# A change to a kernel

A Trainium2 kernel in raw Bass. Each change is traced through the code before it is run; then its result is given, and at the end why.

## The inputs

From the reference program:

~~~python
D_MODEL = 1024
BATCH = 1
SEQ = 512
DEPTH = 2
N_META = 16
MLA_HEADS = 8
Q_LORA = 384
KV_LORA = 256
QK_NOPE = 64
QK_ROPE = 32
V_HEAD = 64
ROPE_THETA = 10000.0
Q_BLOCK = 128
HG_HEADS = 4
HG_KDIM = 128
HG_VDIM = 128
HG_CHUNK = 64
D_FF = 2816
EPS = 1e-6
NEG_BIG = -1e30
F_MIN = 1e-20
MLA_WIDTH = MLA_HEADS * V_HEAD
HG_FWIDTH = HG_HEADS * HG_KDIM
HG_WIDTH = HG_HEADS * HG_VDIM
IN_SPLITS = (Q_LORA, KV_LORA, QK_ROPE, HG_FWIDTH, HG_FWIDTH, HG_WIDTH, HG_WIDTH, D_MODEL, D_MODEL)
D_IN = sum(IN_SPLITS)
DEPTH_2 = 1
SSM_WIDTH = D_MODEL // 2
SSM_GROUP = 16
SSM_GROUPS = SSM_WIDTH // SSM_GROUP
SSM_STATE = 64
N_HEADS = 8
HEAD_DIM = 64
ATTN_WIDTH = N_HEADS * HEAD_DIM
KV_DIM = HEAD_DIM
IDX_HEADS = 4
IDX_DIM = 64
INDEX_TOPK = 256
N_BRANCH = 2
D_FF_2 = -(-8 * D_MODEL // (3 * 256)) * 256
RMS_EPS = 1e-6
DT_MIN = 1e-3
DT_MAX = 1e-1
IN_SIZES = (SSM_WIDTH, ATTN_WIDTH, KV_DIM, KV_DIM, IDX_HEADS * IDX_DIM, IDX_DIM, IDX_HEADS, N_BRANCH * D_MODEL)
def setup_inputs(seed=0):
    out = dict(first_inputs(seed))
    for name, value in second_inputs(seed + 1).items():
        if name != "x":
            out[name + "_2"] = value
    return out
def setup_inputs(seed=0):
    import zlib
    import numpy as np
    out = dict(_drawn_inputs(seed))
    spreads = {}
    factors = {'ffn1_norm': 3.308,
     'mix_norm': 3.058,
     'q_norm': 8.0,
     'kv_norm': 8.0,
     'hg_lb_raw': 2.827,
     'hg_norm': 4.759,
     'ffn2_norm': 3.972,
     'norm1_g_2': 4.723,
     'A_re_2': 64.0,
     'A_im_2': 36.392,
     'log_dt_2': 36.976,
     'B_re_2': 51.296,
     'B_im_2': 51.168,
     'C_re_2': 51.352,
     'C_im_2': 51.816,
     'b_glu_2': 44.317,
     'q_norm_g_2': 8.0,
     'k_norm_g_2': 8.0,
     'idx_k_norm_g_2': 7.672,
     'norm2_g_2': 3.569}
    for name, (base, spread) in spreads.items():
        noise = np.random.default_rng([zlib.crc32(name.encode()), seed]).standard_normal(out[name].shape)
        drawn = base * np.exp(spread * noise) if base else spread * noise
        out[name] = __import__('jax').numpy.asarray(drawn.astype(out[name].dtype))
    for name, factor in factors.items():
        out[name] = (out[name] * factor).astype(out[name].dtype)
    return out
~~~

## The kernel

This version passes the check below. Parts that the changes do not touch are left out, as marked.

~~~python
from contextlib import ExitStack
import numpy as np
import concourse.bass as bass
from concourse import mybir
F32 = mybir.dt.float32
F32R = mybir.dt.float32r
I32 = mybir.dt.int32
ALU = mybir.AluOpType
ACT = mybir.ActivationFunctionType
AX = mybir.AxisListType.X
P = 128
D = 1024
KD = D // P
N_META, SEQ = 16, 512
T1 = N_META + SEQ
DEPTH = 2
EPS = 1e-6
HEADS = 8
NOPE, ROPE, VHEAD = 64, 32, 64
QLORA, KVLORA = 384, 256
KQ, KKV = QLORA // P, KVLORA // P
QK = NOPE + ROPE
HG = 4
# ... lines 24 to 26 left out
GRP, STATE, PCH = 32, 64, 16
# ... lines 28 to 37 left out
U_HG = U_UKV + 8
U_GATE = U_HG + 16
U_PROJ = U_GATE + 16
U_WO = U_PROJ + 16
U_F2 = U_WO + KD
LAYER = U_F2 + FFN_UNITS
assert LAYER % 4 == 0
# ... lines 45 to 54 left out
assert len(KT1) == LAYER
# ... lines 56 to 59 left out
TT1 = [(0, 16)] + [(16 + 128 * i, 128) for i in range(4)]
# ... lines 61 to 80 left out
class Seq:
    def __init__(self, eng, sem):
        self.eng, self.sem, self.base, self.count = eng, sem, 0, 0
    def __call__(self, ins):
        ins.then_inc(self.sem, 1)
        self.count += 1
        self.eng.wait_ge(self.sem, self.base + self.count)
def build(nc, a, out):
    with ExitStack() as ctx:
# ... lines 90 to 105 left out
        ah = at("ah", [P, KD, T1], F32R)
        al = at("al", [P, KD, T1], F32R)
        HK = at("HK", [P, HG, T1], F32, oa)
        HQ = at("HQ", [P, HG, T1], F32, oa + 4 * T1 * 4)
        HF = at("HF", [P, HG, T1], F32, oa + 8 * T1 * 4)
        HGT = at("HGT", [P, HG, T1], F32, oa + 12 * T1 * 4)
# ... lines 112 to 123 left out
        lbt = at("lbt", [P, 5, HG])
# ... lines 125 to 135 left out
        R = at("R", [P, 13120])
# ... lines 137 to 150 left out
        S = {n: ctx.enter_context(nc.semaphore(n)) for n in ("apart s5v_in gate_sig gates_in split_hi split_done gemm_done evacuated norm_act x_ready ss_done rms_done rstd_ok "
                  "silu_done a_done ahi_done a_ready sig_done m_done mhi_done m_ready consts_in params_in "
                  "dve_step act_step cur_ok rot_done rope_ready rope_copied vt_done vt_copied "
                  "hg_act s5_pre kd_ready lv_done merged_lv kq_ready kht_done kht_copied ds_done s_ready o_done o_evac "
                  "hgsq hgss hgrms yb_in ybhi yo_ready oth "
                  "u_perm u_out u_in s5_par tab_ok wt_done wt_copied mk_done mk_copied toep_in x_done z_ok zs_done st_ok "
                  "y_done y_sb y_out y_in gl_in gl_act gl_sig gl_hi gl_ready "
                  "n2_sq n2_ss n2_rms n2_inv n2_done f_var pool_step coef_ok rel_done is_done rel_used negm_ok stored").split()}
        uscr = nc.dram_tensor("u_scratch", [SEQ, CH, NCH], F32, kind="Internal").ap()
        yscr = nc.dram_tensor("y_scratch", [SEQ, CH, NCH], F32, kind="Internal").ap()
        gscr = nc.dram_tensor("gate_scratch", [2 * KD, P, T1], F32, kind="Internal").ap()
        def landed(l, k, i=0):
            return ((B2 // SPL + k // SPL if l is None else l * (LAYER // SPL) + k // SPL) + i + 1) * 16
        def U(l, k, i=0):
            return (B2 + k if l is None else l * LAYER + k) + i * 4
        def apart(eng):
            eng.sem_inc(S["apart"], 1)
        def halves(ap, th):
            return ap.rearrange("p (a t) -> p a t", a=2)
        def psum_pair(k, th):
            return pair[k % PAIRS][:, :, 0:th]
        def tm(i, n=T1):
# ... lines 173 to 178 stand in the diff
        TILES = KD + KQ + KKV + KD + KD
        qT = R[0:QK, 0:4224].rearrange("p (h t) -> p h t", h=HEADS)
        kT = R[0:QK, 4224:8448].rearrange("p (h t) -> p h t", h=HEADS)
        ckr = R[:, 4224:4224 + 5 * T1].rearrange("p (j t) -> p j t", j=5)
        vtok = R[:, 8448:11008].rearrange("p (c v) -> p c v", c=5)
        oT = R[:, 11008:13120].rearrange("p (j t) -> p j t", j=4)
        rstd_q = R[:, 11008:11008 + T1]
        rstd_kv = R[:, 11008 + T1:11008 + 2 * T1]
        vT = tmp[:, 0:4 * T1].rearrange("p (j t) -> p j t", j=4)
        vtok2 = R[:, 0:2560].rearrange("p (c v) -> p c v", c=5)
        attnT = R[:, 2560:3072].rearrange("p (h t) -> p h t", h=HG)
        Sst = R[:, 3072:3584].rearrange("p (h v) -> p h v", h=HG)
        kh = R[:, 3584:4096].rearrange("p (h t) -> p h t", h=HG)
        qt = R[:, 4096:4608].rearrange("p (h t) -> p h t", h=HG)
        qd = [tmp[:, i * 256:i * 256 + 256].rearrange("p (h t) -> p h t", h=HG) for i in range(2)]
        kd = [tmp[:, 1024 + i * 512:1536 + i * 512].rearrange("p (h t) -> p h t", h=HG) for i in range(2)]
        suf = tmp[:, 2048:2560].rearrange("p (h t) -> p h t", h=HG)
        khT = tmp[:, 2560:3072].rearrange("p (h k) -> p h k", h=HG)
# ... lines 197 to 210 left out
        WT = R[:, 9344:10368].rearrange("p (g r) -> p g r", g=8)
        TO = R[:, 10368:11392].rearrange("p (g r) -> p g r", g=8)
        MK = R[0:PCH, 11392:12416].rearrange("p (g r) -> p g r", g=8)
# ... lines 214 to 226 left out
        gates1 = gat[:, :].rearrange("p (m t) -> p m t", t=T1)
# ... lines 228 to 237 left out
        class Attn:
            def __init__(self, tt, name):
                self.tt, self.n = tt, len(tt) * HEADS
                self.sem = {}
                for s in "s_done max_done p_done pt_done pt_copied pv_done osb_ok".split():
# ... lines 243 to 245 left out
                for step in range(self.n):
                    i = step // HEADS
# ... lines 248 to 253 left out
        at1, at2 = Attn(TT1, "mla"), Attn(TT2, "dsa")
        def rounds_until(A, n):
            return A.last[n] + sum(1 for i in range(len(A.tt)) if HEADS * i + HEADS + 1 < n)
        def mask1(i, c0, c1):
            st, sz = TT1[i]
# ... lines 259 to 265 left out
        def _(sp):
            def load(l, k, src, kt, i=0):
                sp.wait_ge(S["gemm_done"], U(l, k, i) + 1)
                apart(sp)
# ... lines 270 to 293 left out
            with sp.Fori(0, DEPTH) as l:
# ... lines 295 to 302 left out
                h0 = QLORA + KVLORA + ROPE
# ... lines 304 to 306 left out
                tiles(l, U_GATE, a["w_in"], 2 * KD, KD, h0 + 2048)
                tiles(l, U_PROJ, a["w_proj_attn"], KD, 4)
                tiles(l, U_PROJ + KD, a["w_proj_rec"], KD, 4)
# ... lines 310 to 320 left out
        def _(pool):
            pool.sem_inc(S["gemm_done"], SPL)
            pool.sem_inc(S["evacuated"], PAIRS)
            def split(l, k, kt, i=0):
                n = kt * P
                pool.wait_ge(S["split_hi"], U(l, k, i) + 1)
                nc.gpsimd.tensor_tensor(wl[:, k % SPL, 0:n], raw[:, k % SPL, 0:n], wh[:, k % SPL, 0:n].bitcast(F32),
                                        ALU.subtract).then_inc(S["split_done"], 1)
            def run(l, k, kts, turns):
                with pool.Fori(0, turns) as i:
                    for j in range(4):
                        split(l, k + j, kts[j], i)
            def ffn(l, ub):
                k = ub
                for nf in SEGS:
                    run(l, k, [KD] * 4, nf // 2)
                    run(l, k + 2 * nf, [nf] * 4, KD // 4)
                    k += 2 * nf + KD
            with pool.Fori(0, DEPTH) as l:
                ffn(l, U_F1)
                for j in range(6):
                    split(l, U_C + j, KD)
                for j in range(6):
                    split(l, U_UQ + j, KQ)
# ... lines 345 to 351 stand in the diff
            split(None, U_IN2 + 12, KD)
            pstep = Seq(pool, S["pool_step"])
            def tables(b):
                for tab, na, nb, xr, xi, kn in ((WW[b % 2], 0, 1, Dr, Di, CH), (EE[b % 2], 2, 3, Cr, Ci, CH + 1)):
                    for g0, n in ((0, 8),) if kn == CH else ((0, 4), (4, 4)):
                        sh = [P, n, kn, PCH]
                        gs = slice(8 * b + g0, 8 * b + g0 + n)
                        part, t = tab[:, g0:g0 + n], bt[:, 0:n * kn * PCH].rearrange("p (g k c) -> p g k c", g=n, k=kn)
                        pstep(nc.gpsimd.tensor_tensor(t, PT[:, nb, gs, 0:kn].unsqueeze(3).broadcast_to(sh),
                                                      xi[:, gs, :].unsqueeze(2).broadcast_to(sh), ALU.mult))
                        pstep(nc.gpsimd.tensor_tensor(part, PT[:, na, gs, 0:kn].unsqueeze(3).broadcast_to(sh),
                                                      xr[:, gs, :].unsqueeze(2).broadcast_to(sh), ALU.mult))
                        add = nc.gpsimd.tensor_tensor(part, part, t, ALU.add)
                        if g0 + n == 8:
                            add.then_inc(S["tab_ok"], 1)
                            tabs[0] += 1
                            pool.wait_ge(S["tab_ok"], tabs[0])
                        else:
                            pstep(add)
                        yield
            tabs = [0]
            for g in range(6):
                split(None, U_GATE2 + g, KD)
            pool.wait_ge(S["coef_ok"], 1)
            first = tables(0)
            for g in (6, 7):
                split(None, U_GATE2 + g, KD)
# ... lines 379 to 381 left out
            for b in range(4):
                split(None, U_GATE2 + EARLY + 2 * b, KD)
                split(None, U_GATE2 + EARLY + 2 * b + 1, KD)
# ... lines 385 to 390 left out
            run(None, U_GLU, [4] * 4, 1)
            run(None, U_PROJ2, [4] * 4, 4)
            run(None, U_WO2, [KD] * 4, 2)
            ffn(None, U_F3)
        @block.tensor
        def _(pe):
# ... lines 397 to 412 left out
            def norm_sum(t, T, pa=aux45):
                pe.wait_ge(S["consts_in"], 16)
                pe.wait_ge(S["x_ready"], t)
                for h in range(2):
                    mm = nc.tensor.matmul(pa[:, h, 0:T // 2], ones, tm(SQA)[:, h * (T // 2):(h + 1) * (T // 2)],
                                          start=True, stop=True)
                mm.then_inc(S["ss_done"], 1)
            def ffn(l, ub, fi, x0, T, nrm):
                th = T // 2
                k, f0 = ub, 0
                for g, nf in enumerate(SEGS):
# ... lines 424 to 434 left out
                    with pe.Fori(0, KD // 4) as i:
                        for j in range(4):
                            gemm(l, k + j, nf, (ah, al), th, i,
# ... lines 438 to 440 left out
            def proj(l, ub, y, th, yr):
                with pe.Fori(0, KD // 4) as i:
                    for j in range(4):
                        gemm(l, ub + j, 4, y, th, i, ready=(lambda kk: (S["yo_ready"], yr + kk + 1)) if j == 0 else None)
# ... lines 445 to 449 left out
            def attention(A, base, lhs_q, rhs_k, v_of, mask_of, between=None):
                tt, sm = A.tt, A.sem
                ctr = {"r": 0}
                def scores(n):
                    i, h = divmod(n, HEADS)
# ... lines 455 to 457 left out
                    back = 1 if wide or (n >= 1 and tt[(n - 1) // HEADS][0] + 128 > 512) else 2
# ... lines 459 to 469 left out
                def round_free():
                    r = ctr["r"]
                    if r:
                        pe.wait_ge(sm["pt_copied"], base * (len(A.rounds) + len(tt)) + r)
                        apart(pe)
                    ctr["r"] += 1
                def turn(n):
                    i, h = divmod(n, HEADS)
                    st, sz = tt[i]
                    pe.wait_ge(sm["p_done"], base * A.n + n + 1)
                    apart(pe)
# ... lines 481 to 488 left out
                def values(n):
                    i, h = divmod(n, HEADS)
# ... lines 491 to 494 left out
                    if i == 0:
                        apart(pe)
# ... lines 497 to 509 left out
                for n in range(A.n):
# ... lines 511 to 517 left out
                    if n >= 2 and (n - 2) % HEADS == HEADS - 1:
                        turn_out((n - 2) // HEADS)
                values(A.n - 1)
                turn_out(len(tt) - 1)
            def v_turns(src, base):
                for i, (st, sz) in enumerate(TT1):
# ... lines 524 to 529 left out
            with pe.Fori(0, DEPTH) as l:
# ... lines 531 to 540 left out
                for j in range(4):
                    gemm(l, U_UQ + j, KQ, (ah, al), th, ready=(lambda kk: (S["x_ready"], xb + KD + kk + 1)) if j == 0 else None)
# ... lines 543 to 548 left out
                gemm(l, U_UQ + 4, KQ, (ah, al), th)
                gemm(l, U_UQ + 5, KQ, (ah, al), th)
                for j in range(8):
# ... lines 552 to 555 left out
                    gemm(l, U_UKV + j, KKV, (ah[:, KQ:KQ + KKV, :], al[:, KQ:KQ + KKV, :]), th,
# ... lines 557 to 562 left out
                pe.wait_ge(S["rope_copied"], 3 * l + 3)
                pe.wait_ge(S["vt_copied"], l * 10 + 5)
                attention(at1, l, lambda h, st, sz: qT[:, h, st:st + sz], lambda h, c0, c1: kT[:, h, c0:c1],
                          lambda x, kn, h: vtok[0:kn, x, h * 64:h * 64 + 64], mask1, hg_inputs)
                pe.wait_ge(S["evacuated"], U(l, U_GATE) + PAIRS)
                pe.wait_ge(at1.sem["pt_copied"], (l + 1) * (len(at1.rounds) + len(TT1)))
                v_turns(lambda j, st, sz: hgv[j][:, st:st + sz], l * 10 + 5)
                lv = 0
                for i, (st, sz) in enumerate(TT1):
                    nl = sz.bit_length()
                    for m in range(nl):
# ... lines 574 to 577 left out
                        for h in range(HG):
# ... lines 579 to 584 left out
                        if lv == 0 or lv >= 3 and lv % 2 == 1 and lv // 2 < 2 * KD:
                            gemm(l, U_GATE + lv // 2, KD, (xh, xl), th)
# ... lines 587 to 590 left out
                    if i >= 1:
                        pe.wait_ge(S["s_ready"], l * 5 + i)
                        pe.wait_ge(S["o_evac"], l * 5 + i)
                    for h in range(HG):
# ... lines 595 to 597 left out
                    for h in range(HG):
# ... lines 599 to 605 left out
                    for h in range(HG):
# ... lines 607 to 609 left out
                def hg_sum(h):
                    pe.wait_ge(S["hgsq"], l * HG + h + 1)
                    if h >= 2:
                        pe.wait_ge(S["hgrms"], l * HG + h - 1)
# ... lines 614 to 617 left out
                pe.wait_ge(S["s_ready"], l * 5 + 5)
                hg_sum(0)
                hg_sum(1)
                for h in range(HG):
                    for x in range(2):
                        gemm(l, U_PROJ + 2 * h + x, 4, (ah[:, 0:4, :], al[:, 0:4, :]), th,
                             ready=(lambda kk: (S["yo_ready"], l * 8 + kk + 1)) if h == x == 0 else None)
                        if x == 0 and 1 <= h < HG - 1:
                            hg_sum(h + 1)
                proj(l, U_PROJ + KD, (ah[:, 4:8, :], al[:, 4:8, :]), th, l * 8 + 4)
# ... lines 628 to 631 left out
            def norm2(j):
# ... lines 633 to 635 left out
                nc.tensor.matmul(bank[0], bd64, tm(SQ, SEQ), start=True, stop=True).then_inc(S["n2_ss"], 1)
# ... lines 637 to 708 left out
            def s5_out(n):
                if GLU_AT <= n < GLU_AT + 4:
                    gemm(None, U_GLU + n - GLU_AT, 4, (ah, al), th, ready=(lambda kk: (S["gl_ready"], kk + 1)) if n == GLU_AT else None)
                if PROJ_AT <= n < PROJ_AT + KD:
                    gemm(None, U_PROJ2 + n - PROJ_AT, 4, (ah[:, 4:8, :], al[:, 4:8, :]), th,
                         ready=(lambda kk: (S["yo_ready"], DEPTH * 8 + kk + 1)) if n == PROJ_AT else None)
# ... lines 715 to 718 left out
            proj(None, U_PROJ2 + KD, (ah[:, 0:4, :], al[:, 0:4, :]), th, DEPTH * 8 + 4)
# ... lines 720 to 722 left out
        def _(act):
# ... lines 724 to 728 left out
            def hi(l, k, i, n):
                act.wait_ge(raw_loaded[k % SPL], landed(l, k, i))
                nc.scalar.activation(wh[:, k % SPL, 0:n], raw[:, k % SPL, 0:n], ACT.Copy).then_inc(S["split_hi"], 1)
            def ahead(l, k, i=0, turns=1):
                kts = KT2 if l is None else KT1 + KT1[:AHEAD]
                if k + AHEAD < len(kts):
                    first = 0 if turns > 1 else 4 * i if isinstance(i, int) else 0
                    n = {kts[k + AHEAD + first + 4 * t] for t in range(turns)}
                    assert len(n) == 1
                    hi(l, k + AHEAD, i, P * n.pop())
            def prep(src, gain, hi, T, sq=SQ):
                nc.scalar.activation(tm(sq, T), src, ACT.Square)
                nc.scalar.activation(hi, src, ACT.Copy, scale=gain).then_inc(S["norm_act"], 1)
# ... lines 742 to 749 left out
            def ffn(l, ub, fi, T, nrm, gain, last):
                k, f0 = ub, 0
                for g, nf in enumerate(SEGS):
                    def turn(i, turns, k=k, f0=f0):
                        for j in range(2):
# ... lines 755 to 759 left out
                            nc.scalar.activation(ah[:, bass.ds(j + i * 2, 1), 0:T].rearrange("p o t -> p (o t)"), tm(A32, T),
                                                 ACT.Copy).then_inc(S["ahi_done"], 1)
# ... lines 762 to 791 left out
            def gates_back(l, ub, T, dst, sets):
                for x in range(2):
                    act.wait_ge(gate_stored[x], sets * (KD * 16) + KD * 16)
                act.wait_ge(S["gemm_done"], U(l, ub + 2 * KD) + SPL)
                act.dma_start(dst, gscr[:, :, 0:T].rearrange("m p t -> p m t")).then_inc(S["gates_in"], 16)
            def merged(l, ub, T, m0):
                for m in range(KD):
                    act.wait_ge(S["m_done"], m0 + m + 1)
                    nc.scalar.activation(mh[:, m, 0:T], tm(MB[m % 2], T), ACT.Copy).then_inc(S["mhi_done"], 1)
                    ahead(l, ub + m)
            def v_copies(dst, base):
                for i, (st, sz) in enumerate(TT1):
                    act.wait_ge(S["vt_done"], base + i + 1)
                    nc.scalar.activation(dst[0:sz, i, :], bank[2 + i % 2][0:sz, :], ACT.Copy).then_inc(S["vt_copied"], 1)
            def attention(A, base, between=None):
                tt, sm = A.tt, A.sem
                for n in range(A.n):
                    i, h = divmod(n, HEADS)
# ... lines 810 to 827 left out
                prep(hT[:, m, :], vec[:, V_GAIN + m:V_GAIN + m + 1], xh[:, m, :], T1, SQ2[m % 2])
                if m < AHEAD:
                    hi(0, m, 0, KD * P)
            act.wait_ge(S["cur_ok"], 1)
            nc.scalar.activation(lbt[:, 1, :], lbt[:, 1, :], ACT.Exp)
            nc.scalar.activation(lbt[:, 2, :], lbt[:, 2, :], ACT.Exp).then_inc(S["act_step"], 1)
            act.wait_ge(S["consts_in"], 16)
            rms(0, T1, D, rstd)
            with act.Fori(0, DEPTH) as l:
                nb = 1 + l * NORMS
                act.wait_ge(S["cur_ok"], l + 2)
                ffn(l, U_F1, l * 2, T1, nb, lambda m: gcur[:, KD + m:KD + m + 1], residual)
                for j in range(KQ + KKV):
                    act.wait_ge(S["evacuated"], U(l, U_C + j) + 1 + PAIRS)
                    prep(ckr[:, j, :], pcur[:, j:j + 1], ah[:, j, :], T1)
                    ahead(l, U_C + j)
                rms(nb + 1, T1, QLORA, rstd_q, aux45, 1, QK ** -0.5)
# ... lines 845 to 858 stand in the diff
                    for q in hg_units(n):
                        ahead(l, U_HG + q)
                    if n == HG_SILU:
                        act.wait_ge(S["evacuated"], U(l, U_HG + 8) + PAIRS)
                        for x in (HQ, HGT):
                            for j in range(4):
                                nc.scalar.activation(x[:, j, :], x[:, j, :], ACT.Silu).then_inc(S["hg_act"], 1)
                    if n == HG_SIG:
                        act.wait_ge(S["evacuated"], U(l, U_HG + 12) + PAIRS)
                        for j in range(4):
                            nc.scalar.activation(HK[:, j, :], HF[:, j, :], ACT.Sigmoid, scale=-1.0)
                            nc.scalar.activation(HF[:, j, :], HF[:, j, :], ACT.Sigmoid).then_inc(S["hg_act"], 1)
                attention(at1, l, hg_inputs)
                v_copies(vtok2, l * 10 + 5)
                lv = g = 0
                for i, (st, sz) in enumerate(TT1):
                    lv += sz.bit_length()
                    while g < 2 * KD and 2 * g + 3 < lv:
                        gate(l, U_GATE, g, T1, l)
                        g += 1
                    act.wait_ge(S["kht_done"], l * 5 + i + 1)
                    nc.scalar.activation(khT[0:sz, :, :], bank[3][0:sz, :].rearrange("p (h k) -> p h k", h=HG),
                                         ACT.Copy).then_inc(S["kht_copied"], 1)
                    act.wait_ge(S["o_done"], l * 5 + i + 1)
                    nc.scalar.activation(HQ[:, :, st:st + sz], bank[2].rearrange("p (h t) -> p h t", h=HG)[:, :, 0:sz],
                                         ACT.Copy, scale=128 ** -0.5).then_inc(S["o_evac"], 1)
                gates_back(l, U_GATE, T1, gates1, l)
                def hg_square(h):
                    nc.scalar.activation(tm(HSQ[h % 2]), HQ[:, h, :], ACT.Square).then_inc(S["hgsq"], 1)
                def hg_rms(h):
                    act.wait_ge(S["hgss"], l * HG + h + 1)
                    nc.scalar.activation(halves(tm(HRMS[h % 2]), T1), (aux45, aux67)[h % 2][:, :, 0:T1 // 2], ACT.Sqrt,
                                         scale=1.0 / 128, bias=eps[:, 0:1]).then_inc(S["hgrms"], 1)
                act.wait_ge(S["o_evac"], l * 5 + 5)
                act.wait_ge(S["ds_done"], l * 5 + 5)
                hg_square(0)
                hg_square(1)
                for j in range(4):
                    nc.scalar.activation(ah[:, j, :], oT[:, j, :], ACT.Copy).then_inc(S["oth"], 1)
                hg_rms(0)
                hg_rms(1)
                for h in range(HG):
                    act.wait_ge(S["yb_in"], l * HG + h + 1)
                    nc.scalar.activation(ah[:, 4 + h, :], tm(A32), ACT.Copy).then_inc(S["ybhi"], 1)
                    if h < HG - 2:
                        hg_square(h + 2)
                    for x in range(2):
                        ahead(l, U_PROJ + 2 * h + x)
                    if h < HG - 2:
                        hg_rms(h + 2)
                merged(l, U_PROJ + KD, T1, l * KD)
# ... lines 910 to 925 left out
            for j in range(4):
# ... lines 927 to 929 left out
                nc.scalar.activation(tm(SG, SEQ).rearrange("p (j c) -> p j c", j=CH), uT[:, j, :].rearrange("p (c j) -> p j c", j=CH),
                                     ACT.Copy).then_inc(S["u_perm"], 1)
# ... lines 932 to 939 left out
            for j in range(6):
# ... lines 941 to 948 left out
                nc.scalar.activation(tm(SQ, SEQ), src, ACT.Square).then_inc(S["n2_sq"], 1)
# ... lines 950 to 975 left out
            def rows_of_chunk(b):
                act.wait_ge(S["wt_done"], b + 1)
                for x in range(2):
                    ins = nc.scalar.activation(WT[:, 4 * x:4 * x + 4, :], bank[x].rearrange("p (g r) -> p g r", g=4), ACT.Copy)
                ins.then_inc(S["wt_copied"], 1)
# ... lines 981 to 985 left out
            for b in range(4):
# ... lines 987 to 999 left out
                nc.scalar.activation(ybuf[:, :], bank[3], ACT.Copy).then_inc(S["y_sb"], 1)
# ... lines 1001 to 1005 left out
            def s5_out(n):
# ... lines 1007 to 1018 left out
                if 0 <= j < 4:
# ... lines 1020 to 1022 left out
                    nc.scalar.activation(ah[:, j, 0:SEQ], uT[:, j, :], ACT.Copy).then_inc(S["gl_act"], 1)
# ... lines 1024 to 1029 left out
                if 0 <= j < 4:
                    act.wait_ge(S["gl_in"], 4 + j + 1)
                    nc.scalar.activation(ah[:, 4 + j, 0:SEQ], glu[j % 3], ACT.Copy).then_inc(S["gl_hi"], 1)
# ... lines 1033 to 1036 left out
            for j in range(4):
                nc.scalar.activation(ah[:, j, 0:SEQ], oT[:, j, 0:SEQ], ACT.Copy).then_inc(S["oth"], 1)
# ... lines 1039 to 1043 left out
        def _(dve):
# ... lines 1045 to 1049 left out
            def prep(t, src, gain, hi, lo, T, first, sq=SQ):
                dve.wait_ge(S["norm_act"], t + 1)
                if first:
                    v.tensor_copy(tm(SQA, T), tm(sq, T))
                else:
                    v.tensor_tensor(tm(SQA, T), tm(SQA, T), tm(sq, T), ALU.add)
                return v.scalar_tensor_tensor(lo, src, gain, hi.bitcast(F32), ALU.mult, ALU.subtract).then_inc(S["x_ready"], 1)
# ... lines 1057 to 1060 left out
            def add_residual(l, k, m, factor, T, i=0):
                dve.wait_ge(S["gemm_done"], U(l, k, i) + 1 + SPL)
                hm = hT[:, m, T1 - T:T1] if isinstance(m, int) else hT[:, bass.ds(m, 1), T1 - T:T1].rearrange("p o t -> p (o t)")
                v.scalar_tensor_tensor(halves(hm, T // 2), psum_pair(k, T // 2), factor, halves(hm, T // 2),
                                       ALU.mult, ALU.add).then_inc(S["evacuated"], 1)
# ... lines 1066 to 1070 left out
            def ffn(l, ub, fi, T, factor, last):
                k, f0, th = ub, 0, T // 2
                apart(dve)
                for g, nf in enumerate(SEGS):
                    with dve.Fori(0, nf // 2) as i:
                        for j in range(2):
                            n = fi * FT + f0 + j + i * 2
                            evac(l, k + 2 * j, tm(GS, T), rstd[:, 0:T], th, i)
                            evac(l, k + 2 * j + 1, tm(US, T), rstd[:, 0:T], th, i)
                            dve.wait_ge(S["silu_done"], n + 1)
                            dve.wait_ge(S["evacuated"], U(l, k + 2 * j + 1, i) + 1 + PAIRS)
                            v.tensor_tensor(tm(A32, T), tm(SG, T), tm(US, T), ALU.mult).then_inc(S["a_done"], 1)
                            dve.wait_ge(S["ahi_done"], n + 1)
                            fsl = bass.ds(j + i * 2, 1)
                            v.tensor_tensor(al[:, fsl, 0:T].rearrange("p o t -> p (o t)"), tm(A32, T),
                                            ah[:, fsl, 0:T].rearrange("p o t -> p (o t)").bitcast(F32), ALU.subtract).then_inc(S["a_ready"], 1)
# ... lines 1087 to 1101 left out
            def merged(l, ub, gates, T, m0):
                def lo(m):
                    dve.wait_ge(S["mhi_done"], m0 + m + 1)
                    v.tensor_tensor(ml[:, m, 0:T], tm(MB[m % 2], T), mh[:, m, 0:T].bitcast(F32), ALU.subtract).then_inc(S["m_ready"], 1)
                for m in range(KD):
# ... lines 1107 to 1111 left out
                    v.tensor_tensor(buf, buf, gates[:, m, :], ALU.add).then_inc(S["m_done"], 1)
# ... lines 1113 to 1115 left out
            def attention(A, base, out_to, between=None):
# ... lines 1117 to 1119 left out
                def row_max(n):
                    i, h = divmod(n, HEADS)
# ... lines 1122 to 1126 left out
                def copies(n):
                    i, h = divmod(n, HEADS)
                    st, sz = tt[i]
                    for stp, chunks in A.rounds:
# ... lines 1131 to 1137 left out
                        if full:
                            ins = v.tensor_copy(ptbuf[n % 2][:, full[0]:full[-1] + 1, 0:sz],
                                                bank[2].rearrange("p (c t) -> p c t", c=4)[:, 0:len(full), 0:sz])
                        if len(full) < len(chunks):
                            kn = tt[chunks[-1]][1]
                            x = len(chunks) - 1
                            ins = v.tensor_copy(ptbuf[n % 2][0:kn, chunks[-1], 0:sz], bank[2][0:kn, x * 128:x * 128 + sz])
                        ins.then_inc(sm["pt_copied"], 1)
                def normalise(i):
                    st, sz = tt[i]
                    dve.wait_ge(sm["pv_done"], base * A.n + (i + 1) * HEADS)
                    step(v.reciprocal(rinv[0:sz, i % 2, :], rsum[0:sz, i % 2, :]))
                    v.tensor_tensor(osb[0:sz, :].rearrange("p (h d) -> p h d", h=HEADS),
                                    bank[3][0:sz, :].rearrange("p (h d) -> p h d", h=HEADS),
                                    rinv[0:sz, i % 2, :].unsqueeze(2).broadcast_to([sz, HEADS, 64]), ALU.mult).then_inc(sm["osb_ok"], 1)
# ... lines 1153 to 1159 left out
                for n in range(A.n):
# ... lines 1161 to 1165 left out
                    if n >= 1 and (n - 1) % HEADS == HEADS - 1:
                        normalise((n - 1) // HEADS)
                    if n >= 2 and (n - 2) % HEADS == HEADS - 1:
                        copy_out((n - 2) // HEADS)
# ... lines 1170 to 1178 left out
            v.tensor_tensor(lbt[:, 1, :], r0, lbt[:, 0, :], ALU.subtract)
            v.tensor_tensor(lbt[:, 2, :], r1, lbt[:, 0, :], ALU.subtract).then_inc(S["cur_ok"], 1)
            dve.wait_ge(S["act_step"], 1)
            step(v.tensor_tensor(lbt[:, 3, :], lbt[:, 1, :], lbt[:, 2, :], ALU.add))
# ... lines 1183 to 1185 left out
            step(v.tensor_tensor(lbt[:, 2, :], lbt[:, 1, :], lbt[:, 2, :], ALU.add))
            v.tensor_tensor(lpar[:, 0, 5:9], lbt[:, 1, :], lbt[:, 1, :], ALU.subtract)
            step(v.tensor_tensor(lpar[:, 1, 5:9], lbt[:, 2, :], lbt[:, 1, :], ALU.subtract))
            for l in range(DEPTH):
                v.tensor_scalar(lpar[:, l, 9:13], lpar[:, l, 5:9], -1.0, 1.0, ALU.mult, ALU.add)
# ... lines 1191 to 1199 left out
            with dve.Fori(0, DEPTH) as l:
                step.base, step.count = start_steps + l * STEPS, 0
                nb, xb = 1 + l * NORMS, KD + l * TILES
                th = T1 // 2
                v.tensor_copy(pcur[:, :], lpar[:, bass.ds(l, 1), :].rearrange("p l n -> p (l n)"))
                v.tensor_copy(gcur[:, 0:3 * KD], vec[:, bass.ds(l * 24, 24)])
                v.tensor_copy(gcur[:, 3 * KD:], gnx[:, bass.ds(l, 1), :].rearrange("p l n -> p (l n)")).then_inc(S["cur_ok"], 1)
                dve.wait_ge(S["cur_ok"], l + 2)
                ffn(l, U_F1, l * 2, T1, 0.5,
                    lambda k: residual(l, k, 0.5, xb, nb, lambda m: gcur[:, KD + m:KD + m + 1], T1))
                for j in range(KQ + KKV):
                    evac(l, U_C + j, ckr[:, j, :], rstd[:, :], th)
                    prep(xb + KD + j, ckr[:, j, :], pcur[:, j:j + 1], ah[:, j, :], al[:, j, :], T1, j in (0, KQ))
                    if j == KQ - 1:
                        dve.wait_ge(S["ss_done"], nb + 2)
                inv_rms(nb + 1, T1, rstd_q)
# ... lines 1216 to 1226 stand in the diff
                inv_rms(nb + 2, T1, rstd_kv)
                for j in range(4):
                    dve.wait_ge(S["gemm_done"], U(l, U_UQ + j) + 1 + SPL)
                    v.tensor_tensor(halves(qT[0:64, 2 * j, :], th), psum_pair(U_UQ + j, th)[0:64], halves(rstd_q[0:64, :], th), ALU.mult)
                    v.tensor_tensor(halves(qT[0:64, 2 * j + 1, :], th), psum_pair(U_UQ + j, th)[64:128], halves(rstd_q[64:128, :], th),
                                    ALU.mult).then_inc(S["evacuated"], 1)
                rope(0)
                evac(l, U_UQ + 4, tm(GS), rstd_q, th)
                evac(l, U_UQ + 5, tm(SG), rstd_q, th)
                for j in range(4):
                    dve.wait_ge(S["gemm_done"], U(l, U_UKV + j) + 1 + SPL)
                    v.tensor_tensor(halves(kT[0:64, 2 * j, :], th), psum_pair(U_UKV + j, th)[0:64], halves(rstd_kv[0:64, :], th), ALU.mult)
                    v.tensor_tensor(halves(kT[0:64, 2 * j + 1, :], th), psum_pair(U_UKV + j, th)[64:128], halves(rstd_kv[64:128, :], th),
                                    ALU.mult).then_inc(S["evacuated"], 1)
                    if j == 0:
                        rope(1, aux45, GS)
                    if j == 1:
                        rope(2, aux67)
                dve.wait_ge(S["rope_copied"], 3 * l + 3)
                apart(dve)
# ... lines 1247 to 1249 left out
                def hg_inputs(n):
                    for q in hg_units(n):
                        evac(l, U_HG + q, hg_dst[q], rstd[:, :], th)
                    if HG_F <= n < HG_F + 4:
                        j = n - HG_F
                        dve.wait_ge(S["hg_act"], l * 12 + 8 + j + 1)
                        step(v.tensor_scalar(HF[:, j, :], HF[:, j, :], pcur[:, 9 + j:10 + j], pcur[:, 5 + j:6 + j], ALU.mult, ALU.add))
                        v.tensor_scalar(HF[:, j, :], HF[:, j, :], 1e-20, None, ALU.max)
                        step(v.tensor_scalar(HK[:, j, :], HK[:, j, :], pcur[:, 9 + j:10 + j], None, ALU.mult))
                attention(at1, l, oT, hg_inputs)
                def due(lv):
                    if lv >= 3 and lv % 2 == 1 and lv // 2 - 1 < 2 * KD:
                        gate(l, U_GATE, lv // 2 - 1, T1, l, rstd[:, :])
                lv = 0
                for i, (st, sz) in enumerate(TT1):
# ... lines 1265 to 1267 left out
                    def merge(m, n, sz=sz):
# ... lines 1269 to 1271 left out
                        apart(dve)
                        dst = attnT[0:sz, :, 0:sz]
                        msk = mask_i[0:sz, m:m + 1, 0:sz]
                        src = bank[n % 2][0:sz, :].rearrange("p (h t) -> p h t", h=HG)
                        if m == 0:
                            v.copy_predicated(dst, msk.broadcast_to([sz, HG, sz]), src[:, :, 0:sz]).then_inc(S["merged_lv"], 1)
                        else:
                            hm = 1 << (m - 1)
                            nb_ = sz // (2 * hm)
                            v.copy_predicated(dst.rearrange("p h (b m) -> p h b m", m=2 * hm)[:, :, :, hm:],
                                              msk.rearrange("p o (b m) -> p o b m", m=2 * hm)[:, :, :, hm:].broadcast_to([sz, HG, nb_, hm]),
# ... lines 1283 to 1292 left out
                    for m in range(1, nl):
# ... lines 1294 to 1302 left out
                        due(lv)
                        nb_ = sz // (2 * hm)
                        step(v.tensor_tensor(sb[:, :, :, 0:hm], sb[:, :, :, 0:hm],
                                             fb[:, :, :, 2 * hm - 1:2 * hm].broadcast_to([P, HG, nb_, hm]), ALU.mult))
                        step(v.tensor_tensor(fb[:, :, :, hm:], fb[:, :, :, hm:],
                                             fb[:, :, :, hm - 1:hm].broadcast_to([P, HG, nb_, hm]), ALU.mult))
                        merge(m - 1, lv - 1)
                        lv += 1
                    v.tensor_tensor(kh[:, :, 0:sz], HK[:, :, st:st + sz], suf[:, :, 0:sz], ALU.mult)
                    v.tensor_tensor(qt[:, :, 0:sz], HQ[:, :, st:st + sz], HF[:, :, st:st + sz], ALU.mult).then_inc(S["kq_ready"], 1)
                    merge(nl - 1, lv - 1)
                    dve.wait_ge(S["ds_done"], l * 5 + i + 1)
                    ds = bank[3].rearrange("p (h v) -> p h v", h=HG)
                    if i == 0:
                        v.tensor_copy(Sst[:, :, :], ds).then_inc(S["s_ready"], 1)
                    else:
                        for h in range(HG):
# ... lines 1320 to 1340 stand in the diff
                    lambda k: residual(l, k, 0.5, xb + 2 * KD + KQ + KKV, nb + 4, lambda m: gcur[:, 3 * KD + m:3 * KD + m + 1], T1))
                assert step.count == STEPS, step.count
            step.base, step.count = start_steps + DEPTH * STEPS, 0
            n2 = 1 + DEPTH * NORMS
            X2 = KD + DEPTH * TILES
            th = SEQ // 2
            for m in range(KD):
                dve.wait_ge(S["norm_act"], X2 + m + 1)
                if m == 0:
                    v.tensor_copy(tm(SQA, SEQ), tm(SQ2[0], SEQ)).then_inc(S["x_ready"], 1)
                else:
                    v.tensor_tensor(tm(SQA, SEQ), tm(SQA, SEQ), tm(SQ2[m % 2], SEQ), ALU.add).then_inc(S["x_ready"], 1)
                dve.wait_ge(S["x_ready"], X2 + m + 1)
            rstd1 = rstd[:, N_META:T1]
            dve.wait_ge(S["ss_done"], n2 + 1)
            step(v.tensor_tensor(halves(rstd2[:, :], th), aux45[:, :, 0:th], halves(rstd1, th), ALU.mult))
            v.tensor_tensor(rstd2[:, :], rstd2[:, :], rstd1, ALU.mult).then_inc(S["f_var"], 1)
# ... lines 1358 to 1362 left out
            def norm2(j):
# ... lines 1364 to 1366 left out
                v.reciprocal(tm(US, SEQ), tm(GS, SEQ)).then_inc(S["n2_inv"], 1)
                dve.wait_ge(S["n2_inv"], j + 1)
                v.scalar_tensor_tensor(t, t, vec[:, g:g + 1], tm(US, SEQ), ALU.mult, ALU.mult).then_inc(S["n2_done"], 1)
# ... lines 1370 to 1373 left out
            def reduce_angle(x, t):
                step(v.tensor_scalar(t, x, 1.0 / (2 * np.pi), MAGIC, ALU.mult, ALU.add))
                step(v.tensor_scalar(t, t, MAGIC, None, ALU.subtract))
                for part in (TWO_PI_HI, TWO_PI_MID, TWO_PI_LO):
                    step(v.scalar_tensor_tensor(x, t, -part, x, ALU.mult, ALU.add))
# ... lines 1379 to 1381 left out
            kidx = con[:, C_KIDX:C_KIDX + CH + 1].unsqueeze(1).broadcast_to([P, GRP, CH + 1])
# ... lines 1383 to 1385 left out
            def discretise():
# ... lines 1387 to 1391 left out
                v.tensor_tensor(MG[:, :, :], art.unsqueeze(2).broadcast_to([P, GRP, CH + 1]), kidx, ALU.mult).then_inc(S["s5_pre"], 1)
                yield
                step(v.tensor_tensor(ang4[:, 0], thr.unsqueeze(2).broadcast_to([P, GRP, CH + 1]), kidx, ALU.mult))
                for n in (1, 2, 3, 0):
                    step(v.tensor_scalar(ang4[:, n], ang4[:, 0], con[:, C_PH + n:C_PH + n + 1], None, ALU.add))
# ... lines 1397 to 1399 left out
                step(v.tensor_scalar(cth, thr, float(np.pi / 2), None, ALU.add))
# ... lines 1401 to 1410 left out
                step(v.tensor_scalar(nr, nr, 1.0, None, ALU.subtract))
# ... lines 1412 to 1414 left out
                step(v.tensor_tensor(den, c0_, c1_, ALU.add))
                step(v.reciprocal(den, den))
                for dst, (x1, y1), (x2, y2), op in ((cr, (nr, ar), (abi, ai), ALU.add), (ci, (abi, ar), (nr, ai), ALU.subtract)):
# ... lines 1418 to 1423 left out
                crb, cib = (x.unsqueeze(2).broadcast_to([P, GRP, PCH]) for x in (cr, ci))
                for n, (dst, x1, x2, op) in enumerate(((Dr, Br, Bi, ALU.subtract), (Di, Bi, Br, ALU.add))):
                    step(v.tensor_tensor(t0, x2, cib, ALU.mult))
                    step(v.tensor_tensor(dst, x1, crb, ALU.mult))
                    ins = v.tensor_tensor(dst, dst, t0, op)
                    if n == 0:
                        step(ins)
                ins.then_inc(S["coef_ok"], 1)
                dve.wait_ge(S["coef_ok"], 1)
                v.memset(TO[:, :, :], 0.0)
            def index_score(n):
# ... lines 1435 to 1440 left out
                else:
                    v.scalar_tensor_tensor(negm[i], relb[n % 2][:, 0:K], w, negm[i], ALU.mult, ALU.add).then_inc(S["rel_used"], 1)
                dve.wait_ge(S["rel_used"], n + 1)
                if h == 3:
                    step(v.tensor_tensor(negm[i][:, K - 128:K], negm[i][:, K - 128:K], causal, ALU.add))
# ... lines 1446 to 1486 left out
            cidx = con[:, C_CIDX:C_CIDX + NCH].unsqueeze(1).broadcast_to([P, 8, NCH])
            for b in range(4):
                g8 = slice(8 * b, 8 * b + 8)
                x = tmp[:, 512:1024].rearrange("p (g c) -> p g c", g=8)
                step(v.tensor_tensor(x, th8[:, g8].unsqueeze(2).broadcast_to([P, 8, NCH]), cidx, ALU.mult))
# ... lines 1492 to 1494 left out
                step(v.tensor_copy(m8v, MG[:, g8, CH].unsqueeze(2).broadcast_to([P, 8, NCH])))
# ... lines 1496 to 1501 left out
                for x in range(2):
                    ins = v.tensor_copy(MK[:, 4 * x:4 * x + 4, :], bank[2 + x][0:PCH, :].rearrange("p (g r) -> p g r", g=4))
                ins.then_inc(S["mk_copied"], 1)
# ... lines 1505 to 1511 left out
                step(v.tensor_tensor(x1t, x1t, x2t, ALU.add))
                v.tensor_tensor_scan(z_out, m8, x1t, 0.0, ALU.mult, ALU.add).then_inc(S["z_ok"], 1)
# ... lines 1514 to 1520 left out
                v.tensor_tensor(S65[:, :, 1:NCH + 1], x1t.rearrange("p (g c) -> p g c", g=8), x2t.rearrange("p (g c) -> p g c", g=8),
                                ALU.subtract).then_inc(S["st_ok"], 1)
                dve.wait_ge(S["st_ok"], b + 1)
                pick(3)
            def s5_out(n):
                pick(1)
                j = n - SKIP_AT
                if 0 <= j < 4:
# ... lines 1529 to 1531 left out
                    v.scalar_tensor_tensor(uv, uv, vec[:, V_D + j:V_D + j + 1], yT[:, j, :].rearrange("p (j c) -> p j c", j=CH),
                                           ALU.mult, ALU.add).then_inc(S["gl_in"], 1)
                j = n - SKIP_AT - 2
                if 0 <= j < 4:
                    dve.wait_ge(S["gl_act"], 2 * j + 2)
                    v.tensor_tensor(al[:, j, 0:SEQ], uT[:, j, :], ah[:, j, 0:SEQ].bitcast(F32), ALU.subtract).then_inc(S["gl_ready"], 1)
                j = n - GLU_AT - 4
                if 0 <= j < 4:
                    dve.wait_ge(S["gl_hi"], j + 1)
                    v.tensor_tensor(al[:, 4 + j, 0:SEQ], glu[j % 3], ah[:, 4 + j, 0:SEQ].bitcast(F32), ALU.subtract).then_inc(S["yo_ready"], 1)
                j = n - GLU_AT - 1
                if 0 <= j < 4:
                    dve.wait_ge(S["gemm_done"], U(None, U_GLU + j) + 1 + SPL)
                    if j == 3:
                        dve.wait_ge(S["yo_ready"], DEPTH * 8 + 1)
# ... lines 1547 to 1556 left out
            attention(at2, 0, oT, s5_out)
            for j in range(4):
                dve.wait_ge(S["oth"], DEPTH * 4 + j + 1)
                v.tensor_tensor(al[:, j, 0:SEQ], oT[:, j, 0:SEQ], ah[:, j, 0:SEQ].bitcast(F32), ALU.subtract).then_inc(S["yo_ready"], 1)
# ... lines 1561 to 1567 left out
def shape_constants():
# ... lines 1569 to 1585 left out
    inv = np.float32(10000.0) ** (-np.arange(ROPE // 2, dtype=np.float32) / np.float32(ROPE // 2))
    ang = inv[r % (ROPE // 2)][:, None] * np.arange(T1, dtype=np.float32)[None, :]
# ... lines 1588 to 1596 left out
def layouts(x):
# ... lines 1598 to 1603 left out
    f["w_kpe"] = np.tile(n["w_in"][:, :, pe0:pe0 + ROPE], (1, 1, 4))
    q = n["w_uq"].reshape(DEPTH, QLORA, HEADS, QK)
    f["w_uq"] = np.concatenate([q[..., :NOPE].reshape(DEPTH, QLORA, -1), q[..., NOPE:].reshape(DEPTH, QLORA, -1)], axis=-1)
    kv = n["w_ukv"].reshape(DEPTH, KVLORA, HEADS, NOPE + VHEAD)
# ... lines 1608 to 1611 left out
    u, q2, k2, v2, qi, ki, wi, gates = np.split(w, np.cumsum([512, 512, 64, 64, 256, 64, 4]), axis=1)
# ... lines 1613 to 1639 left out
~~~

## The check

Each version is built for the chip and then run in the instruction-level simulator with its race detector on. The run must end, and the outputs must be finite and agree with the reference within bounds. A version can fail by a data race, a semaphore race, a deadlock, NaN or inf, wrong values, a read of memory that it has not written, or a refusal by the build. The simulator fills memory that was never written with NaN and refuses most reads of bytes that still belong to an earlier tile.

## Change 1, to the kernel above

~~~diff
--- before.py
+++ after.py
@@ -173,6 +173,7 @@
             return tmp[:, i * T1:i * T1 + n]
         GS, US, A32, SG, SQ, SQA = range(6)
         SQ2 = (SQ, GS)
+        ROPED = (SQ, SQA, A32)
         HSQ, HRMS = (SQ, SQA), (GS, SG)
         MB = (A32, US)
         NORMS = 5
@@ -345,7 +346,16 @@
                 run(l, U_UKV, [KKV] * 4, 2)
                 run(l, U_HG, [KD] * 4, 4)
                 run(l, U_GATE, [KD] * 4, 4)
-                run(l, U_PROJ, [4] * 4, 4)
+                pool.wait_ge(S["s_ready"], l * 5 + 5)
+                for j in range(4):
+                    pool.wait_ge(S["oth"], l * 4 + j + 1)
+                    nc.gpsimd.tensor_tensor(al[:, j, :], oT[:, j, :], ah[:, j, :].bitcast(F32), ALU.subtract).then_inc(S["yo_ready"], 1)
+                for h in range(HG):
+                    pool.wait_ge(S["ybhi"], l * HG + h + 1)
+                    nc.gpsimd.tensor_tensor(al[:, 4 + h, :], tm(A32), ah[:, 4 + h, :].bitcast(F32), ALU.subtract).then_inc(S["yo_ready"], 1)
+                    for x in range(2):
+                        split(l, U_PROJ + 2 * h + x, 4)
+                run(l, U_PROJ + KD, [4] * 4, 2)
                 run(l, U_WO, [KD] * 4, 2)
                 ffn(l, U_F2)
             run(None, U_IN2, [KD] * 4, 3)
@@ -845,14 +855,14 @@
                 rms(nb + 2, T1, KVLORA, rstd_kv, aux67)
                 for j in range(1 + 6 + 8):
                     ahead(l, U_C + 5 + j)
-                    if j == 7:
+                    if j == 6:
                         act.wait_ge(S["rope_ready"], 3 * l + 1)
-                        nc.scalar.activation(kT[64:96, :, :], tm(A32)[64:96, :].unsqueeze(1).broadcast_to([ROPE, HEADS, T1]),
+                        nc.scalar.activation(kT[64:96, :, :], tm(ROPED[0])[64:96, :].unsqueeze(1).broadcast_to([ROPE, HEADS, T1]),
                                              ACT.Copy).then_inc(S["rope_copied"], 1)
                     if j in (9, 10):
                         act.wait_ge(S["rope_ready"], 3 * l + j - 7)
                         for x in range(4):
-                            ins = nc.scalar.activation(qT[64:96, 4 * (j - 9) + x, :], tm(A32)[32 * x:32 * x + 32, :], ACT.Copy)
+                            ins = nc.scalar.activation(qT[64:96, 4 * (j - 9) + x, :], tm(ROPED[j - 8])[32 * x:32 * x + 32, :], ACT.Copy)
                         ins.then_inc(S["rope_copied"], 1)
                 v_copies(vtok, l * 10)
                 def hg_inputs(n):
@@ -1216,11 +1226,8 @@
                 def rope(n, pa=aux45, src=SG):
                     dve.wait_ge(S["rot_done"], 3 * l + n + 1)
                     v.tensor_tensor(tm(US), tm(src), con[:, C_COS:C_COS + T1], ALU.mult)
-                    if n >= 1:
-                        dve.wait_ge(S["rope_copied"], 3 * l + n)
-                        apart(dve)
                     step(v.tensor_tensor(halves(tm(A32), th), pa[:, :, 0:th], halves(con[:, C_SIN:C_SIN + T1], th), ALU.mult))
-                    v.tensor_tensor(tm(A32), tm(US), tm(A32), ALU.add).then_inc(S["rope_ready"], 1)
+                    v.tensor_tensor(tm(ROPED[n]), tm(US), tm(A32), ALU.add).then_inc(S["rope_ready"], 1)
                     dve.wait_ge(S["rope_ready"], 3 * l + n + 1)
                     apart(dve)
                 evac(l, U_C + 5, tm(SG), rstd[:, :], th)
@@ -1320,21 +1327,19 @@
                             ins = v.scalar_tensor_tensor(Sst[:, h, :], Sst[:, h, :], HF[:, h, st + sz - 1:st + sz], ds[:, h, :], ALU.mult, ALU.add)
                         ins.then_inc(S["s_ready"], 1)
                     dve.wait_ge(S["s_ready"], l * 5 + i + 1)
-                for j in range(4):
-                    dve.wait_ge(S["oth"], l * 4 + j + 1)
-                    v.tensor_tensor(al[:, j, :], oT[:, j, :], ah[:, j, :].bitcast(F32), ALU.subtract).then_inc(S["yo_ready"], 1)
                 for h in range(HG):
                     dve.wait_ge(S["hgrms"], l * HG + h + 1)
                     g = tm(HRMS[h % 2])
                     step(v.reciprocal(g, g))
                     step(v.tensor_tensor(tm(US), HQ[:, h, :], g, ALU.mult))
+                    if h >= 1:
+                        dve.wait_ge(S["yo_ready"], l * 8 + 4 + h)
+                        apart(dve)
                     v.scalar_tensor_tensor(tm(A32), tm(US), pcur[:, 13:14], HGT[:, h, :], ALU.mult, ALU.mult).then_inc(S["yb_in"], 1)
                     if h == 0:
                         dve.wait_ge(S["gates_in"], l * 16 + 16)
                     for x in range(2):
                         gated(l, U_PROJ + 2 * h + x, 2 * h + x, gates1, T1)
-                    dve.wait_ge(S["ybhi"], l * HG + h + 1)
-                    v.tensor_tensor(al[:, 4 + h, :], tm(A32), ah[:, 4 + h, :].bitcast(F32), ALU.subtract).then_inc(S["yo_ready"], 1)
                 merged(l, U_PROJ + KD, gates1, T1, l * KD)
                 residual(l, U_WO, 1.0, xb + KD + KQ + KKV, nb + 3, lambda m: gcur[:, 2 * KD + m:2 * KD + m + 1], T1)
                 ffn(l, U_F2, l * 2 + 1, T1, 0.5,
~~~

### Trace

1. The hunks, in order:
   - Hunk 1 adds `ROPED = (SQ, SQA, A32)`, which names tmp slots 4, 5 and 2.
   - Hunk 2 (Pool) replaces `run(l, U_PROJ, [4] * 4, 4)`. It now waits `s_ready`, writes four `al[:, j]`, then per head writes `al[:, 4 + h]` and does two splits, then `run(l, U_PROJ + KD, [4] * 4, 2)`. It touches oT, ah, al, A32, `oth`, `ybhi`, `yo_ready`, `split_done`.
   - Hunk 3 (ACT) moves the kT rope copy from j 7 to j 6 and reads `ROPED[...]`.
   - Hunk 4 (DVE) makes `rope` write `ROPED[n]` and drops the `rope_copied` wait for n >= 1.
   - Hunk 5 (DVE) removes the `al` subtractions and the `ybhi`/`oth` waits, and adds a `yo_ready` wait for h >= 1.

2. Rope slots. rope(0) writes A32 as scratch and SQ as its result, rope(1) writes SQA, rope(2) writes A32. ACT reads `ROPED[0]` = SQ, `ROPED[9-8]` = SQA, `ROPED[10-8]` = A32, so the names match. Could rope(1)'s scratch write to A32 hit a pending ACT read? ACT now reads A32 only for n = 2, after `rope_ready` 3l+3, so the removed wait has nothing left to guard there.

3. Could SQ or SQA still be in use when rope writes them? The last ACT write of SQ is `prep` of ckr j = 4, and DVE waits `norm_act` before reading it. PE reads SQA in the norm sum for nb+2. `inv_rms(nb + 2, ...)` stands before rope(0) and rope(1). Its body is left out, but ACT's `rms(nb + 2, T1, KVLORA, rstd_kv, aux67)` produces the root it inverts from that very sum. DVE still waits `rope_copied` 3l+3 before evacuating into vT. These lines give no conflict.

4. The move to j 6. `kT[64:96]` overlaps ckr (both begin at 4224). ACT waits `rope_ready` 3l+1, which DVE signals after the ckr preps, so the overwrite is ordered. For progress, rope(0) needs the rotation behind `U_UQ + 3`. By j = 6 ACT has run `ahead` for `U_C + 11` = `U_UQ + 5`, so all the needed high halves are issued. No cycle forms here.

5. Pool operands. All are SBUF (al, oT, ah, tmp) with the subtraction that DVE used and the same shapes, and no PSUM is touched, which the Trainium skill's PSUM page forbids to GpSimd. oT was written before the scan ended, and `s_ready` l*5+5 comes from DVE after `ds_done`, which PE signals after the UKV gemms that read al. Those bytes are ordered.

6. Does the wait on `s_ready` block something the scan needs? The five tiles have bit lengths 5, 8, 8, 8, 8, so lv runs 0..36. Gate gemms occur at lv 0 and odd 3..31, units 0..15, all split by `run(l, U_GATE, ...)` before the wait. PROJ units may be loaded and have high halves, but no scan step needs their `split_done`. The scan finishes.

7. A32 reuse in the head loop. For h = 1 DVE waits `yo_ready` l*8+5. Pool has posted 4 for oT and 1 for head 0, which is its read of A32. h = 3 waits l*8+7, four plus three. The counts match, and the old same-engine protection is replaced.

8. Head 0 in layer 0. ACT issues `hg_square(0)`, `hg_square(1)`, four `oth`, `hg_rms(0)`, `hg_rms(1)`. PE issues `hg_sum(0)` and `hg_sum(1)` before any PROJ gemm, so both roots complete. DVE posts `yb_in` 1, ACT posts `ybhi` 1, Pool writes al[4] and splits `U_PROJ + 0` and `U_PROJ + 1`. PE has `yo_ready` 1..4 and runs those two gemms. DVE takes both in `gated`.

9. Head 1: what does each queue wait for next?
   - Pool: `pool.wait_ge(S["ybhi"], l * HG + h + 1)` = 2, and only after that `split(l, U_PROJ + 2 * h + x, 4)` for units 2 and 3.
   - ACT is still in its h = 0 turn. After `ybhi` 1 it does `hg_square(2)`, two `ahead`, then `hg_rms(2)`, which opens with `act.wait_ge(S["hgss"], l * HG + h + 1)` = 3. Its `ybhi` 2 comes only in the following turn.
   - PE at h = 1, x = 0 issues `gemm(l, U_PROJ + 2, ...)`, and only afterwards, under `if x == 0 and 1 <= h < HG - 1`, calls `hg_sum(h + 1)` = `hg_sum(2)`, which supplies `hgss` 3.

10. Does that gemm really need Pool's split of unit 2? The body of `gemm` is left out. The low half `wl[:, k % SPL]` is written only by Pool's split, which posts `split_done`, and the product of unit 2 needs it. With SPL slots in rotation, waiting for this split is what makes the gemm correct. The Trainium skill's TensorE page states that matmuls start and complete in program order, so `hg_sum(2)`'s matmuls cannot pass a held gemm on that queue.

11. The chain closes: Pool's split of unit 2 waits for `ybhi` 2; ACT's `ybhi` 2 stands behind `hg_rms(2)`, which waits for `hgss` 3; PE's `hgss` 3 stands behind the gemm of unit 2; that gemm waits for Pool's split of unit 2. Could DVE break it? DVE's head-1 work needs `hgrms` 2 and `yo_ready` 5, both available, so it posts `yb_in` 2 and then waits in `gated` for the gemm of unit 2. It supplies none of the missing counts. `high` halves issued by `ahead` do not help either, since the missing piece is the low half. Before the change, Pool split all PROJ units with no `ybhi` wait, so the cycle is new.

12. Remaining place: `yo_ready` is now raised by Pool in the loop and by DVE in the tail. The stop in layer 0 comes before that hand-over.

13. Ranking. The rope change closes on its lines, and the al and A32 accesses are ordered. The four-way wait in head 1 of layer 0 does not depend on timing, so it is forecast to occur on every schedule: the run should stop with ACT at `hgss` 3, Pool at `ybhi` 2 and PE at the split of `U_PROJ + 2`.

Verdict before the run: it deadlocks (chance of passing: 3 in 100).

### Result

The version deadlocked.

~~~text
DeadlockException: Deadlock detected!
simulate(): machine quiescent with 12 timeline(s) still parked — deadlock:
  Core 0: PE waits for PL, PL waits for ACT, ACT waits for PE.
  The program has branches, so an instruction said to be still to come may never run.
  Core 0: PE is stuck at I-8605 (EventSemaphore, just before kernel.py:419): split_done (Sem119) is 122 and must be >= 123. PL I-2100 (TensorTensor, kernel.py:328) adds 1 on each pass of its loop, and PL is stuck in that loop at I-2547; 144 more instructions would add to it.
  Core 0: PL is stuck at I-2547 (TensorTensor, kernel.py:355): ybhi (Sem161) is 1 and must be >= 2. ACT I-16433 (Activation, kernel.py:912) adds 1 on each pass of its loop, and ACT is stuck in that loop at I-16444; 3 more instructions would add to it
~~~

## Trying a fix

Steps 9 to 11 found this fault: PE stuck at `split_done` 123 is the held gemm of `U_PROJ + 2`, PL stuck at `ybhi` 2 is head 1's wait ahead of that split, and ACT has yet to pass `hg_rms(2)`. The repair must give Pool's splits of a head before its `ybhi` wait.

~~~diff
--- before.py
+++ after.py
@@ -352,8 +352,8 @@
                     nc.gpsimd.tensor_tensor(al[:, j, :], oT[:, j, :], ah[:, j, :].bitcast(F32), ALU.subtract).then_inc(S["yo_ready"], 1)
                 for h in range(HG):
+                    for x in range(2):
+                        split(l, U_PROJ + 2 * h + x, 4)
                     pool.wait_ge(S["ybhi"], l * HG + h + 1)
                     nc.gpsimd.tensor_tensor(al[:, 4 + h, :], tm(A32), ah[:, 4 + h, :].bitcast(F32), ALU.subtract).then_inc(S["yo_ready"], 1)
-                    for x in range(2):
-                        split(l, U_PROJ + 2 * h + x, 4)
                 run(l, U_PROJ + KD, [4] * 4, 2)
                 run(l, U_WO, [KD] * 4, 2)
~~~

Units 2 and 3 then need only `ybhi` 1 and their high halves, so PE reaches `hg_sum(2)`, ACT passes `hg_rms(2)` and posts `ybhi` 2. Head 2 repeats this with unit 4 and `hg_sum(3)`. DVE's `yo_ready` counts stay the same. The risk is a second fault behind the stop: the tail's reuse of A32, likely held by the gemm that waits `yo_ready` 8, or the rope slots in layer 1. Both look ordered, so a pass is expected. Chance of passing: 86 in 100.

The patched version passed the check.

The run confirms that the stop is gone and that the forecast's two orderings raised no report; it was not run on a chip. What holds A32 in the tail stays a guess at left-out lines. The patch cures the fault and keeps Pool's subtractions. The "must" before the patch is too strict: issuing `hg_sum(h + 1)` before the gemm of `U_PROJ + 2 * h` would also take a link out of the cycle, though that was not run. It gives up the early start of a head's `al[:, 4 + h]`, now behind two splits. The rope hunk passed with the rest.

## Why change 1 failed

Each queue meets its waits in program order, so a wait also holds everything that stands behind it; the message shows it for Pool, stuck at its `ybhi` wait with 144 instructions still to come that would add to `split_done`. Before the change, `run(l, U_PROJ, [4] * 4, 4)` fed PE on a queue with no `ybhi` wait, and DVE took that wait after `gated`, with no split behind it.

A chip would be harmed too: the Trainium skill's page on debugging hangs lists an unsatisfiable set of semaphore waits as a cause of kernel hangs. The hang was not run on a chip.

The trace in hindsight. The forecast of the deadlock was right, and steps 9 to 11 decided it. Step 13 is false in "four-way wait": three engines wait (PE, Pool, ACT), through four links. Step 10 inferred the `split_done` wait from a left-out `gemm` body; the message settles that PE waits on this count. Step 11 also rested on the unseen body of `gated`, step 4 on the unseen rotation lines, and step 3 on that of `inv_rms`. ACT's exact stop at `hgss` 3 stays unprinted. The patched version keeps the `ROPED` change of steps 2 to 4, Pool's subtractions for all heads and the `yo_ready` hand-over of step 12. The first two ran in both layers, and the hand-over to DVE came once, after them; none gave a report.

To carry over. When work that waits on another engine's result is moved onto another queue, list what stands behind the new wait. Then check whether the producer of the awaited count needs any of it, directly or through the program order of other engines. If it does, placing that feeding work ahead of the wait can be enough.
